# A change to a kernel

A Trainium2 kernel in raw Bass. Each change is traced through the code before it is run; then its result is given, and at the end why.

## The inputs

From the reference program:

~~~python
D_MODEL = 1024
BATCH = 1
SEQ = 256
DEPTH = 2
N_MOD = 6
EPS = 1e-6
SSM_EXPAND = 2
SSM_D_INNER = SSM_EXPAND * D_MODEL
SSM_HEAD_DIM = 64
SSM_HEADS = SSM_D_INNER // SSM_HEAD_DIM
SSM_GROUPS = 4
SSM_STATE = 128
SSM_CONV = 4
SSM_CHUNK = 128
SSM_CONV_DIM = SSM_D_INNER + 2 * SSM_GROUPS * SSM_STATE
ATT_HEAD_DIM = 64
ATT_KV_HEADS = D_MODEL // ATT_HEAD_DIM
ATT_PATTERNS = ((128, 1), (512, 4), (2048, 16))
ATT_GROUPS = len(ATT_PATTERNS)
ATT_Q_HEADS = ATT_GROUPS * ATT_KV_HEADS
ATT_WIDTH = ATT_KV_HEADS * ATT_HEAD_DIM
REL_BUCKETS = 32
REL_MAX_DIST = 2048
HY_SIZES = (SSM_D_INNER, SSM_CONV_DIM, SSM_HEADS, ATT_Q_HEADS * ATT_HEAD_DIM, ATT_WIDTH, ATT_WIDTH)
HY_SPLITS = tuple(int(v) for v in np.cumsum(HY_SIZES)[:-1])
HY_IN_DIM = sum(HY_SIZES)
HY_OUT_DIM = SSM_D_INNER + ATT_WIDTH
CONV_WIDTH = 31
FFN_HIDDEN = -(-8 * D_MODEL // (3 * 256)) * 256
N_EVEN = (DEPTH + 1) // 2
N_ODD = DEPTH // 2
GRID_W = 64
CTX_LEN = 256
N_MIXERS = 2
NORM_EPS = 1e-6
def setup_inputs(seed=0):
    out = dict(first_inputs(seed))
    for name, value in second_inputs(seed + 1).items():
        if name != "x":
            out[name + "_2"] = value
    return out
def setup_inputs(seed=0):
    import zlib
    import numpy as np
    out = dict(_drawn_inputs(seed))
    spreads = {}
    factors = {'hy_conv_b': 8.0,
     'hy_d_skip': 3.451,
     'hy_ssm_norm_g': 4.3,
     'rel_table': 8.0,
     'cv_b_pw1': 8.0,
     'cv_b_dw': 7.63,
     'cv_ln_g': 4.998,
     'cv_ln_b': 8.0,
     'cv_b_pw2': 8.0,
     'norm_g_2': 3.548,
     'rwkv_w1_2': 8.0,
     'rwkv_w2_2': 8.0,
     'rwkv_a0_2': 8.0,
     'rwkv_k_k_2': 3.28,
     'rwkv_k_a_2': 3.434,
     'rwkv_lnx_g_2': 7.622,
     'rwkv_lnx_b_2': 8.0,
     'mla_q_norm_g_2': 8.0,
     'mla_w_qb_2': 3.243,
     'mla_kv_norm_g_2': 8.0}
    for name, (base, spread) in spreads.items():
        noise = np.random.default_rng([zlib.crc32(name.encode()), seed]).standard_normal(out[name].shape)
        drawn = base * np.exp(spread * noise) if base else spread * noise
        out[name] = __import__('jax').numpy.asarray(drawn.astype(out[name].dtype))
    for name, factor in factors.items():
        out[name] = (out[name] * factor).astype(out[name].dtype)
    return out
~~~

## The kernel

This version passes the check below. Parts that the changes do not touch are left out, as marked.

~~~python
import math
from contextlib import ExitStack
import numpy as np
import concourse.bass as bass
from concourse import mybir
F32 = mybir.dt.float32
U8 = mybir.dt.uint8
I32 = mybir.dt.int32
ACT = mybir.ActivationFunctionType
ALU = mybir.AluOpType
AX = mybir.AxisListType.X
P = 128
D = 1024
T = 256
KT = D // P
# ... lines 16 to 51 left out
class Steps:
    def __init__(self, eng, sem, done=0):
        self.eng, self.sem, self.done, self.n = eng, sem, done, 0
    def __call__(self, ins):
        self.n += 1
        ins.then_inc(self.sem, 1)
        self.eng.wait_ge(self.sem, self.done + self.n)
# ... lines 59 to 87 left out
def stage_setup(nc, k, a, cvec):
    with ExitStack() as ctx:
        landed = ctx.enter_context(nc.semaphore("setup_landed"))
        silu_done = ctx.enter_context(nc.semaphore("setup_silu"))
        block = ctx.enter_context(nc.Block())
        @block.sync
        def _(sp):
            sp.dma_start(cvec, a["cvec"][:, 0:D].to_broadcast([P, D])).then_inc(landed, 16)
            for n in range(RING):
                sp.dma_start(k.ring[:, n, :], k.stream[n]).then_inc(k.slot_landed[n], 16)
            sp.dma_start(k.par[:], a["par"]).then_inc(landed, 16)
            sp.dma_start(k.con[:], a["con"]).then_inc(landed, 16)
            sp.dma_start(k.x[:], a["xt"]).then_inc(k.x_landed, 16)
            sp.wait_ge(landed, 48)
        @block.scalar
        def _(act):
            act.wait_ge(landed, 48)
            nc.scalar.activation(cvec, cvec, ACT.Silu).then_inc(silu_done, 1)
# ... lines 106 to 109 left out
        block = ctx.enter_context(nc.Block())
        @block.sync
        def _(sp):
            load_ahead(k, sp, first, RING)
            sp.wait_ge(k.x_landed, 16)
        @block.vector
        def _(dve):
            for j in range(RING):
                wait_slot(k, dve, first + j)
                w = k.ring[:, (first + j) % RING, :]
                for q in range(4):
                    c = 4 * j + q
                    wt = w[:, q * D:(q + 1) * D]
                    ins = mod_tile(nc, wt, wt, vec, out[:, c:c + 1], bias[:, c:c + 1])
                ins.then_inc(k.slot_used, 1)
def keep_warm(k, pe, bank, n):
    for _ in range(n):
# ... lines 127 to 129 left out
def stage_norms(nc, k, jobs, nt, width, name):
    count = len(jobs)
    with ExitStack() as ctx:
# ... lines 133 to 135 left out
        summed = ctx.enter_context(nc.semaphore("norm_summed"))
        step = ctx.enter_context(nc.semaphore("norm_step"))
        rooted = ctx.enter_context(nc.semaphore("norm_rooted"))
        block = ctx.enter_context(nc.Block())
        half = nt // 2
        @block.scalar
        def _(act):
# ... lines 143 to 148 left out
            for n, (src, scale, bias, dst) in enumerate(jobs):
                if bias is not None:
                    act.wait_ge(step, count + 2 * n + 2)
                    for i in range(1, nt, 2):
                        nc.scalar.activation(dst[:, i, :], sq[:, n, i, :], ACT.Identity, bias=bias[:, i:i + 1],
                                             scale=scale[:, i:i + 1])
        @block.tensor
        def _(pe):
            keep_warm(k, pe, 7, 2)
            for n in range(count):
                for i in range(nt):
                    if i == 0:
                        pe.wait_ge(squared, 2 * n + 1)
                    if i == half:
                        pe.wait_ge(squared, 2 * n + 2)
                    mm = pe.matmul(k.psum[n][:, 0:width], const(k, "ones"), sq[:, n, i, :], start=(i == 0),
                                   stop=(i == nt - 1))
                mm.then_inc(summed, 1)
            keep_warm(k, pe, 7, 7 if nt == KT else 4)
# ... lines 168 to 187 left out
        block = ctx.enter_context(nc.Block())
        @block.vector
        def _(dve):
            for out, sc, g in pairs:
                nc.vector.scalar_tensor_tensor(out, sc, 1.0, g, ALU.add, ALU.mult)
# ... lines 193 to 220 left out
        block = ctx.enter_context(nc.Block())
# ... lines 222 to 226 left out
        def _(sp):
            sp.dma_start(wdt[:], a["wdt"]).then_inc(wdt_landed, 16)
            sp.dma_start(rel[:], a["rel_table"]).then_inc(bias_in, 16)
            sp.dma_start(onehot[:], a["bias_onehot"]).then_inc(bias_in, 16)
            sp.dma_start(neg[:], a["bias_neg"]).then_inc(bias_in, 16)
            load_ahead(k, sp, first, NFIRST)
            sp.wait_ge(bias_masked, 1)
            sp.dma_start(table.ap(), flat[:]).then_inc(bias_kept, 16)
            sp.wait_ge(bias_kept, 16)
        @block.gpsimd
        def _(pool):
            pool.dma_start(mod_w, a["mod_rest"][0]).then_inc(mod_landed, 16)
            for j in range(1, NPIECE):
                pool.wait_ge(mod_half, j)
                pool.dma_start(mod_w, a["mod_rest"][j]).then_inc(mod_landed, 16)
# ... lines 242 to 302 left out
        def _(act):
            for n in range(NFIRST):
                for p in turns(n):
                    for e in range(2):
                        act.wait_ge(conv_summed, 2 * p + e + 1)
                        nc.scalar.activation(y[:, 2 * p + e + ST_XS, :], acc[:, e, :], ACT.Silu).then_inc(conv_stored, 1)
                act.wait_ge(k.slot_used, first + n + 1)
                nc.scalar.copy(y[:, place(n) + 2:place(n) + 4, :],
                               k.psum[2 * (n % 2) + 1].rearrange("p (i t) -> p i t", i=2)).then_inc(stored_act, 1)
DT, DA, ACS, TOTAL, DT_END = range(5)
def stage_ssm(nc, k, a, h, y, dtok, vec, table, bias_landed):
    first = FIRST["hyin"] + NFIRST
    NT = 40
    with ExitStack() as ctx:
        def sb(name, shape):
            return ctx.enter_context(nc.sbuf_tensor("ssd_" + name, shape, F32))
# ... lines 319 to 333 left out
        landed, done, summed, dt_ready, hd_ready = (sem(n) for n in ("headrow_landed", "dt_act", "dt_summed", "dt_ready",
                                                                     "hd_ready"))
        dt_step = sem("dt_step")
        turned, rows_up = sem("turned"), sem("rows_up")
# ... lines 338 to 345 left out
        block = ctx.enter_context(nc.Block())
# ... lines 347 to 355 left out
        def _(sp):
            sp.dma_start(hrow[:], a["headrow"].rearrange("p (r h) -> p r h", r=2)).then_inc(landed, 16)
            load_ahead(k, sp, first, NT // 4)
            sp.wait_ge(gated, 4)
            for i in range(3):
                load_bias(sp, y, table, bias_landed, i)
        @block.gpsimd
        def _(pool):
            for j in range(NPIECE, 16):
                if j > NPIECE:
                    pool.wait_ge(mod_half, j - NPIECE)
                pool.dma_start(mod_w, a["mod_rest"][j]).then_inc(mod_landed, 16)
        @block.tensor
        def _(pe):
# ... lines 370 to 394 left out
            def rows(g, b):
# ... lines 396 to 432 left out
            pe.matmul(k.psum[1][:, 0:64], const(k, "ones"), hd[:, DA, :], start=True, stop=True).then_inc(summed, 1)
# ... lines 434 to 458 left out
        def _(dve):
# ... lines 460 to 472 left out
            dve.wait_ge(done, 2)
# ... lines 474 to 477 left out
            dve.wait_ge(done, 3)
# ... lines 479 to 485 left out
            dve.wait_ge(done, 1)
# ... lines 487 to 489 left out
            dve.wait_ge(summed, 1)
            s(nc.vector.tensor_copy(hd[:, ACS, :], k.psum[0][:, 0:64]))
            s(nc.vector.tensor_tensor(w[:, BACK, :], k.psum[1][:, 0:64], hd[:, ACS, :], ALU.subtract))
            dve.wait_ge(done, 4)
            nc.vector.tensor_tensor(hd[:, DT_END, :], hd[:, DT, :], w[:, EXPD, :], ALU.mult).then_inc(hd_ready, 1)
            for g in range(4):
                bt, ct, xs, hv = group(g)
                dve.wait_ge(turned, g + 1)
# ... lines 498 to 515 left out
                for b in range(4):
# ... lines 517 to 519 left out
                    nc.vector.tensor_tensor(seg[:, b, :, :], seg[:, b, :, :], cb[:, b // 2, :].unsqueeze(
                        1).to_broadcast([P, 4, P]), ALU.mult).then_inc(weighted, 1)
                for half in range(2):
                    dve.wait_ge(rowed, g * 2 + (half + 1))
                    nc.vector.tensor_tensor(cdec[:, half, :, :], cdec[:, half, :, :], ct[:, P:2 * P].unsqueeze(
                        1).to_broadcast([P, 4, P]), ALU.mult).then_inc(cdone, 1)
# ... lines 526 to 549 left out
        def _(act):
            def store(t):
# ... lines 552 to 562 left out
                nc.scalar.copy(dst, k.psum[6 + pair % 2].rearrange("p (i t) -> p i t", i=2)).then_inc(stored, 1)
            act.wait_ge(landed, 16)
            nc.scalar.activation(w[:, AROW, 0:HEADS], hrow[:, 1, :], ACT.Exp).then_inc(done, 1)
            act.wait_ge(dt_step, 2)
            nc.scalar.activation(w[:, EXPD, :], w[:, ABS, :], ACT.Exp, scale=-1.0).then_inc(done, 1)
            act.wait_ge(dt_step, 3)
            nc.scalar.activation(w[:, LOG1, :], w[:, ONEP, :], ACT.Ln).then_inc(done, 1)
# ... lines 570 to 575 left out
            nc.scalar.activation(w[:, EXPD, :], w[:, BACK, :], ACT.Exp).then_inc(done, 1)
# ... lines 577 to 584 left out
            for g in range(4):
# ... lines 586 to 595 left out
                nc.scalar.copy(state[:], k.psum[3][:]).then_inc(state_down, 1)
# ... lines 597 to 618 left out
def stage_attention(nc, k, a, y, table, bias_landed, gain):
    NQ, NPAIR = 3 * P, 8
    first = FIRST["hyout"]
    with ExitStack() as ctx:
        def sb(name, shape):
            return ctx.enter_context(nc.sbuf_tensor("att_" + name, shape, F32))
# ... lines 625 to 634 left out
        exped, normed, turned, p_down = (sem(n) for n in ("exped", "normed", "turned", "p_down"))
# ... lines 636 to 638 left out
        block = ctx.enter_context(nc.Block())
        def rows(e):
# ... lines 641 to 644 left out
        def _(sp):
            for i in range(3, NPAIR):
                sp.wait_ge(early_biased, 2 * (i - 2))
                load_bias(sp, y, table, bias_landed, i)
            load_ahead(k, sp, first, 4)
        @block.tensor
        def _(pe):
# ... lines 652 to 686 left out
            def turn(i):
                for e in range(2):
# ... lines 689 to 696 left out
                    mm.then_inc(turned, 1)
# ... lines 698 to 725 left out
        def _(dve):
            s = Steps(dve, step)
            def biased(i, e, late):
                if late:
                    dve.wait_ge(late_scored, i + 1)
                    src = k.banks[:, 1024 * e:1024 * e + 3 * T].rearrange("p (g v) -> p g v", g=3)
                    dst, lo, n = prob[:, i % 2, e, :, 0:T], 0, T
                else:
                    dve.wait_ge(early_scored, i + 1)
                    src = k.psum[4 + e][:, 0:NQ].rearrange("p (g v) -> p g v", g=3)
                    dst, lo, n = prob[:, i % 2, e, :, T:NQ], 1, P
                nc.vector.tensor_tensor_reduce(dst, src, bias[i % 3][:, e, :, 0:n], -0.125, 3e38, ALU.add, ALU.min,
                                               stat[:, i, e, lo:lo + 1]).then_inc(
                                                   late_biased if late else early_biased, 1)
            def norm(i):
                for e in range(2):
# ... lines 742 to 746 left out
                    if i >= 2:
                        dve.wait_ge(turned, 2 * (i - 2) + e + 1)
# ... lines 749 to 755 left out
            for i in range(NPAIR + 2):
                if i < NPAIR:
                    dve.wait_ge(bias_landed[i % 3], 96 * (i // 3 + 1))
                    if i >= 2:
                        dve.wait_ge(turned, 2 * (i - 1))
# ... lines 761 to 777 left out
        def _(act):
            def exps(i):
                for e in range(2):
                    for late in (True, False):
                        lo, n0, n1 = (0, 0, T) if late else (1, T, NQ)
                        act.wait_ge(late_biased if late else early_biased, 2 * i + e + 1)
                        p = prob[:, i % 2, e, :, n0:n1]
                        nc.scalar.activation(p, p, ACT.Exp, bias=stat[:, i, e, lo:lo + 1], scale=-1.0,
                                             accum_out=stat[:, i, e, 2 + lo:3 + lo]).then_inc(exped, 1)
            def probs(i):
                for e in range(2):
                    act.wait_ge(turned, 2 * i + e + 1)
                    if i >= 2:
                        act.wait_ge(o_up, i - 1)
                    nc.scalar.copy(ptok[:, i % 2, e, :], k.psum[6 + e][:, 0:NQ]).then_inc(p_down, 1)
# ... lines 793 to 801 left out
def stage_out(nc, k, first, rhs, gain, ahead=RING):
    groups = 2
    per = -(-len(rhs) // KT)
    with ExitStack() as ctx:
        done = ctx.enter_context(nc.semaphore("out_done"))
        block = ctx.enter_context(nc.Block())
        @block.sync
        def _(sp):
            load_ahead(k, sp, first, groups * per - RING + ahead)
# ... lines 811 to 825 left out
        def _(dve):
            for grp in range(groups):
                dve.wait_ge(k.slot_used, first + (grp + 1) * per)
                for i in range(4):
                    m = grp * 4 + i
                    nc.vector.scalar_tensor_tensor(k.x[:, m, :], k.psum[m][:, 0:T], gain[:, m:m + 1], k.x[:, m, :],
                                                   ALU.mult, ALU.add)
def stage_ffn(nc, k, h, up, down, gain, which, mods, cvec, vectors, bias, ahead=RING):
# ... lines 834 to 836 left out
    with ExitStack() as lay:
        hid = lay.enter_context(nc.sbuf_tensor(f"ffn_hidden{which}", [P, FT, T], F32))
        with ExitStack() as ctx:
            gate = ctx.enter_context(nc.sbuf_tensor(f"ffn_gate{which}", [P, 2, 512], F32))
# ... lines 841 to 858 left out
            def _(sp):
                sp.dma_start(vec[:].rearrange("p v n -> p (v n)"), cvec.to_broadcast([P, nv * D])).then_inc(
                    vec_landed, 16)
                load_ahead(k, sp, up, count)
            @block.gpsimd
            def _(pool):
                for n in range(2):
                    pool.dma_start(mod_w[:, n, :], mods[n]).then_inc(mod_landed[n], 16)
                def load(j, t):
                    pool.wait_ge(mod_summed, t * RING + (j + 1))
                    pool.dma_start(mod_w[:, j % 2, :], mods[t * RING + (j + 2)]).then_inc(mod_landed[j % 2], 16)
                with pool.Fori(0, turns) as t:
                    for j in range(RING):
                        load(j, t)
                for j in range(turns * RING, NM - 2):
                    load(j, 0)
            @block.tensor
            def _(pe):
                rhs = [h[:, kt, :] for kt in range(KT)]
                def one(j, t):
                    pe.wait_ge(stored, t * RING + (j + 1))
                    b = 2 * (j % 2)
                    outs = [k.psum[b + i // 2][:, (i % 2) * T:(i % 2 + 1) * T] for i in range(4)]
                    slot_products(k, pe, up + j, t, rhs, outs).then_inc(k.slot_used, 1)
                over_slots(pe, one)
            @block.scalar
            def _(act):
                act.wait_ge(vec_landed, 16)
                nc.scalar.activation(vec[:], vec[:], ACT.Silu).then_inc(vec_ready, 1)
                def one(j, t):
                    act.wait_ge(k.slot_used, t * RING + (up + j + 1))
                    act.wait_ge(stored, t * RING + (j + 1))
                    nc.scalar.activation(gate[:, j % 2, :], k.psum[2 * (j % 2)][:], ACT.Silu).then_inc(gated, 1)
                over_slots(act, one)
            @block.vector
            def _(dve):
# ... lines 895 to 908 left out
                def one(j, t):
# ... lines 910 to 914 left out
                    nc.vector.tensor_tensor(hid[:, bass.ds(t * 8 + 2 * j, 2), :].rearrange("p a t -> p (a t)"),
                                            gate[:, j % 2, :], k.psum[2 * (j % 2) + 1][:], ALU.mult).then_inc(
# ... lines 917 to 919 left out
def stage_conformer(nc, k, a, h):
# ... lines 921 to 923 left out
    with ExitStack() as lay:
# ... lines 925 to 928 left out
        with ExitStack() as ctx:
# ... lines 930 to 936 left out
            step = ctx.enter_context(nc.semaphore("cv_step"))
# ... lines 938 to 940 left out
            def _(sp):
                load_ahead(k, sp, first, NS)
                sp.dma_start(k.ctx[:], a["ctxt"]).then_inc(ctx_landed, 16)
                sp.wait_ge(ctx_landed, 16)
            @block.gpsimd
            def _(pool):
                nc.gpsimd.memset(u[:, :, 0:PAD], 0.0).then_inc(padded, 1)
                for n, i in enumerate(ON_PE):
                    nc.gpsimd.tensor_tensor(
                        diag[:, n, :, :], const(k, "ident").unsqueeze(1).to_broadcast([P, TAPS, P]),
                        row(k, "dw", i * (TAPS + 1), TAPS).unsqueeze(2).to_broadcast([P, TAPS, P]),
                        ALU.mult).then_inc(diag_made, 1)
# ... lines 953 to 968 left out
            def _(act):
                for j in range(NS):
                    act.wait_ge(k.slot_used, first + j + 1)
                    for i in range(2):
                        m = 2 * j + i
                        nc.scalar.activation(sig[:, m, :], k.psum[2 * j + 1][:, i * T:(i + 1) * T], ACT.Sigmoid,
                                             bias=row(k, "pw1b", 8 + m)).then_inc(sigmoid, 1)
                for n, i in enumerate(ON_PE):
                    act.wait_ge(convolved, n + 1)
                    nc.scalar.activation(v[:, i, :], k.psum[2 * n][:, 0:T], ACT.Identity,
                                         bias=row(k, "dw", i * (TAPS + 1) + TAPS))
            @block.vector
            def _(dve):
                done = 0
                U = 5
                def gate(tiles):
# ... lines 985 to 989 left out
                def convolve(tiles, done):
# ... lines 991 to 995 left out
                    dve.wait_ge(step, done + g)
                    with dve.Fori(0, PAD // U) as t:
                        s = Steps(dve, step, t * (U * g) + (done + g))
                        for j in range(U):
# ... lines 1000 to 1005 left out
                            dve.wait_ge(step, s.done + s.n)
# ... lines 1007 to 1010 left out
                done = convolve([0, 1], done)
                gate(range(2, KT))
                dve.wait_ge(gated, KT)
                done = convolve([2, 3], done)
                convolve([4], done)
        with ExitStack() as ctx:
# ... lines 1017 to 1020 left out
            summed = ctx.enter_context(nc.semaphore("cv_summed"))
            step = ctx.enter_context(nc.semaphore("cv_lnstep"))
# ... lines 1023 to 1026 left out
            def _(pe):
                for i in range(KT):
                    mm = pe.matmul(k.psum[0][:, 0:T], const(k, "ones"), v[:, i, :], start=(i == 0), stop=(i == 7))
                mm.then_inc(meant, 1)
                keep_warm(k, pe, 2, 4)
                pe.wait_ge(squared, 1)
                for i in range(KT):
                    mm = pe.matmul(k.psum[1][:, 0:T], const(k, "ones"), sq[:, i, :], start=(i == 0), stop=(i == 7))
                mm.then_inc(summed, 1)
                keep_warm(k, pe, 2, 9)
            @block.vector
            def _(dve):
# ... lines 1039 to 1043 left out
                dve.wait_ge(summed, 1)
# ... lines 1045 to 1050 left out
            def _(act):
                act.wait_ge(centred, 1)
                nc.scalar.activation(sq[:], v[:], ACT.Square).then_inc(squared, 1)
                act.wait_ge(step, 2)
                nc.scalar.activation(mean[:, 1, :], mean[:, 1, :], ACT.Sqrt).then_inc(rooted, 1)
                act.wait_ge(scaled, 1)
                for i in range(KT):
                    nc.scalar.activation(u[:, i, PAD:], v[:, i, :], ACT.Silu, bias=row(k, "lnb", i),
                                         scale=row(k, "lng", i))
# ... lines 1060 to 1064 left out
            def _(sp):
                load_ahead(k, sp, first, 2)
            @block.tensor
            def _(pe):
                rhs = [u[:, kt, PAD:] for kt in range(KT)]
                for j in range(2):
                    outs = [k.psum[4 * j + i][:, 0:T] for i in range(4)]
                    slot_products(k, pe, first + j, 0, rhs, outs).then_inc(k.slot_used, 1)
            @block.scalar
            def _(act):
                for m in range(KT):
                    act.wait_ge(k.slot_used, first + m // 4 + 1)
                    nc.scalar.activation(v[:, m, :], k.psum[m][:, 0:T], ACT.Identity,
                                         bias=row(k, "pw2b", m)).then_inc(biased, 1)
            @block.vector
            def _(dve):
                for m in range(KT):
                    dve.wait_ge(biased, m + 1)
                    nc.vector.scalar_tensor_tensor(k.x[:, m, :], v[:, m, :], k.mod[:, 64 + m:65 + m], k.x[:, m, :],
                                                   ALU.mult, ALU.add)
# ... lines 1085 to 1088 left out
MLA_SCALE = 1.0 / math.sqrt(96.0)
def mod2(k, layer, part, ctx=False):
    c = 24 * layer + part
    return k.next_mod[:, int(ctx), c:c + 8]
def stage_rwkv_in(nc, k, a, h, lora, rkv, mixes):
    R, K, V, G, W, A = range(6)
    HALF = KT // 2
    with ExitStack() as ctx:
        def sb(name, *shape):
            return ctx.enter_context(nc.sbuf_tensor(name, [P, *shape], F32))
# ... lines 1099 to 1103 left out
        step, ends, summed, lora_up, proj_up, evac = (
# ... lines 1105 to 1110 left out
        block = ctx.enter_context(nc.Block())
# ... lines 1112 to 1115 left out
        def _(sp):
            sp.dma_start(w1[:], a["lora_in"]).then_inc(k.w1_landed, 16)
            sp.dma_start(w0, a["rkvg"][0:3, 0].rearrange("j p c m -> p j c m")).then_inc(w0_landed, 16)
            for j in (K, R, V, G):
                for half in range(2):
                    at = slice(HALF * half, HALF * half + HALF)
                    sp.wait_ge(mixed[j], HALF * (half + 1))
                    sp.dma_start(mixes[j, :, at, :], place[j][:, at, :]).then_inc(dumped, 16)
            sp.wait_ge(dumped, 128)
        @block.gpsimd
        def _(pool):
            nc.gpsimd.tensor_copy(xs[:, :, 0:1], hs[:, :, 1:2])
            nc.gpsimd.tensor_copy(xs[:, :, T - 1:T], hs[:, :, T - 2:T - 1]).then_inc(ends, 1)
            for n, j in enumerate((V, G)):
                for kt in range(KT):
                    pool.wait_ge(scaled, KT * n + kt + 1)
                    nc.gpsimd.tensor_tensor(place[j][:, kt, :], place[j][:, kt, :], h[:, kt, :], ALU.add).then_inc(
                        mixed[j], 1)
        @block.vector
        def _(dve):
            s = Steps(dve, step)
            for half in range(2):
# ... lines 1138 to 1141 left out
                nc.vector.scalar_tensor_tensor(xs[:, at, :], xs[:, at, :], 0.5, hs[:, at, :], ALU.mult,
                                               ALU.subtract).then_inc(summed, 1)
                dve.wait_ge(summed, half + 1)
# ... lines 1145 to 1170 left out
        def _(act):
            act.wait_ge(lora_up, 1)
            for d in range(2):
                rows = slice(64 * d, 64 * d + 64)
                nc.scalar.activation(lora[rows, 0, :], k.psum[0][rows, :], ACT.Tanh)
            act.wait_ge(lora_up, 2)
            for d in range(2):
                rows = slice(64 * d, 64 * d + 64)
                nc.scalar.copy(lora[rows, 1, :], k.psum[1][rows, :])
            act.wait_ge(summed, 2)
            for j in (V, G):
                for kt in range(KT):
                    nc.scalar.activation(place[j][:, kt, :], xx[:, kt, :], ACT.Copy, scale=row(k, "mu", 8 * j + kt)).then_inc(
# ... lines 1184 to 1237 left out
def stage_rwkv_scan(nc, k, a, lora, rkv, mixes, xa, o):
# ... lines 1239 to 1255 left out
    with ExitStack() as ctx:
# ... lines 1257 to 1267 left out
        def sb(name, *shape):
            return ctx.enter_context(nc.sbuf_tensor("rw_" + name, [P, *shape], F32))[:]
# ... lines 1270 to 1283 left out
        ATb, Xb, outer = sb("at", LCH, LCH), sb("x", LCH // 2, LCH), sb("outer", 144)
# ... lines 1285 to 1351 left out
            def _(sp):
                sp.dma_start(starts, a["chunk_starts"]).then_inc(consts, 16)
                sp.dma_start(gmask, a["gram_mask"]).then_inc(consts, 16)
                sp.dma_start(sel[0:8, :], a["head_sel"]).then_inc(consts, 16)
                sp.dma_start(half2, a["half_masks"]).then_inc(consts, 16)
                sp.wait_ge(consts, 64)
            @block.vector
            def _(dve):
                nc.vector.memset(er.rearrange("p (c s) -> p c s", s=LCH)[:, :, LCH - 1], 1.0)
                nc.vector.memset(en.rearrange("p (c s) -> p c s", s=LCH)[:, :, LCH - 1], 1.0)
                nc.vector.memset(eps, GN_EPS)
                kas = row(k, "rw", 0, 9 * KT).rearrange("p (n j) -> p n j", j=9)[:, :, KA]
                nc.vector.tensor_scalar(omka, kas, -1.0, 1.0, ALU.mult, ALU.add)
                nc.vector.scalar_tensor_tensor(cen, headones, -1.0 / 64, ident, ALU.mult, ALU.add)
        block = ctx.enter_context(nc.Block())
# ... lines 1367 to 1439 left out
        def _(pe):
# ... lines 1441 to 1482 left out
            def turned(out, src):
# ... lines 1484 to 1697 left out
        def _(act):
            def turned_in(ap):
                return ap.rearrange("p (c s) -> p c s", s=LCH)
            def exponents(n, d):
# ... lines 1702 to 1720 left out
                nc.scalar.activation(kd[:, d, :], av[:, d, :], ACT.Identity, bias=omka[:, n:n + 1],
                                     scale=par(n, KA)).then_inc(exps_done, 1)
            for item in items:
                kind, n = item[0:2]
                if kind == "kk" and item[2] == 0:
# ... lines 1726 to 1729 left out
                    nc.scalar.activation(sq, kx(n), ACT.Square, scale=par(n, KK_)).then_inc(sq_done, 1)
# ... lines 1731 to 1734 left out
                elif kind == "kk" and item[2] == 1:
# ... lines 1736 to 1738 left out
                    nc.scalar.copy(kstT[0:8, :], bank(*item)[0:8, 0:P]).then_inc(kkt_down, 1)
# ... lines 1740 to 1774 left out
                elif kind == "akv":
# ... lines 1776 to 1780 left out
                    nc.scalar.copy(KP[d][:, :, e, :], bank(*item).rearrange("p (c v) -> p c v", v=64)).then_inc(
                        akv_down, 1)
                elif kind == "pq":
# ... lines 1784 to 1787 left out
                    nc.scalar.copy(dst, bank(*item).rearrange("p (c b v) -> p c b v", c=4, b=2)).then_inc(pq_down, 1)
                elif kind == "gr":
# ... lines 1790 to 1793 left out
                    for h in range(2):
                        dst = GR[n % 2][d].rearrange("p (c h) v -> p c h v", h=2)[:, 4 * half:4 * half + 4, h, :]
                        nc.scalar.copy(dst, bank(*item, h)[:, 0:384].rearrange("p (c v) -> p c v", c=4)).then_inc(
# ... lines 1797 to 1813 left out
                elif kind == "rows":
# ... lines 1815 to 1819 left out
                    nc.scalar.copy(rkv[:, n % 2, item[2], :], k.psum[PROJ]).then_inc(proj_done, 1)
                elif kind == "read" and item[2] == 2:
# ... lines 1822 to 1824 left out
                    nc.scalar.activation(rst, bank(*item)[:, 0:8], ACT.Sqrt, bias=eps, scale=1.0 / 64).then_inc(
                        var_down, 1)
                elif kind == "read" and item[2] == 3:
# ... lines 1828 to 1830 left out
                    nc.scalar.copy(rstT[0:8, :], bank(*item)[0:8, 0:P]).then_inc(yt_down, 1)
        @block.vector
        def _(dve):
# ... lines 1834 to 1872 left out
            for item in items:
# ... lines 1874 to 1889 left out
                elif kind == "gram":
# ... lines 1891 to 1896 left out
                    for e in range(2):
                        v.tensor_tensor(BG[n % 3][d][:, :, e, 64:128], bank(*item, e).rearrange(
                            "p (c v) -> p c v", c=8), gmask.unsqueeze(1).to_broadcast([P, 8, 64]), ALU.mult).then_inc(
# ... lines 1900 to 1912 left out
                elif kind == "chain" and item[2] < NCK - 1:
# ... lines 1914 to 1916 left out
                    v.tensor_tensor(U[:, (c + 1) % 2, :, :], k.psum[c % 2][:, 0:P].rearrange("p (d v) -> p d v", d=2),
                                    lam[:, n % 4, :, c + 1:c + 2].to_broadcast([P, 2, 64]), ALU.mult).then_inc(u_done, 1)
# ... lines 1919 to 1955 left out
def second_block(nc, k, a):
# ... lines 1957 to 1959 left out
    with ExitStack() as lay:
        lora = lay.enter_context(nc.sbuf_tensor("lora", [P, 2, 512], F32))
        rkv = lay.enter_context(nc.sbuf_tensor("rkv", [P, 2, 3, 512], F32))
        with nc.sbuf_tensor("h_both", [P, KT, 512], F32) as h:
# ... lines 1964 to 1971 left out
def stage_mla_in(nc, k, a, h, rope, qc, kvc, kpe, gate):
    first = FIRST["mlain"]
    X = slice(T, 2 * T)
    with ExitStack() as ctx:
        turned = ctx.enter_context(nc.sbuf_tensor("kpe_turned", [P, T], F32))
        act_evac = ctx.enter_context(nc.semaphore("mlain_act_evac"))
        step = ctx.enter_context(nc.semaphore("mlain_step"))
        b = k.psum
        block = ctx.enter_context(nc.Block())
        @block.sync
        def _(sp):
            load_ahead(k, sp, first, 4)
        @block.tensor
        def _(pe):
# ... lines 1986 to 1998 left out
            for j in range(2):
                wait_slot(k, pe, first + 2 + j)
                if j == 1:
                    pe.wait_ge(act_evac, 2)
# ... lines 2003 to 2006 left out
        def _(act):
            act.wait_ge(k.slot_used, first + 1)
            nc.scalar.copy(qc[:, 0:2, :].rearrange("p i t -> p (i t)"), b[0][:]).then_inc(act_evac, 1)
            nc.scalar.copy(qc[:, 2, :], b[1][:, 0:T]).then_inc(act_evac, 1)
            act.wait_ge(k.slot_used, first + 2)
            for i in range(2):
                nc.scalar.copy(kvc[:, i, :], b[3 + i][:])
            for j in range(2):
                act.wait_ge(k.slot_used, first + 3 + j)
                for i in range(2):
                    nc.scalar.activation(gate[:, 4 * j + 2 * i:4 * j + 2 * i + 2, :].rearrange("p i t -> p (i t)"),
                                         b[(6, 0)[j] + i][:], ACT.Silu)
        @block.vector
        def _(dve):
            s = Steps(dve, step)
            dve.wait_ge(k.slot_used, first + 2)
            nc.vector.tensor_copy(kpe[:, 0:T], b[2][:, 0:T])
# ... lines 2024 to 2036 stand in the diff
        def _(sp):
            load_ahead(k, sp, first, 3)
        @block.tensor
        def _(pe):
            w = k.ring[:, first % RING, :]
            wait_slot(k, pe, first)
            for m in range(8):
                for kt in range(2):
                    mm = pe.matmul(b[m][:], w[:, kt * D + m * P:kt * D + (m + 1) * P], kvc[:, kt, :],
                                   start=(kt == 0), stop=(kt == 1))
                mm.then_inc(done, 1)
# ... lines 2048 to 2053 stand in the diff
                                       start=(kt == 0), stop=(kt == 1))
                    mm.then_inc(done, 1)
            for sl, (lo, tiles, banks) in enumerate((((0, D), 8, range(0, 4)), ((0, 512), 8, range(4, 8)))):
                wait_slot(k, pe, first + 1 + sl)
                w = k.ring[:, (first + 1 + sl) % RING, :]
                for m in range(tiles):
                    bk = banks[m // 2]
                    if m % 2 == 0:
                        pe.wait_ge(dve_evac, bk + 1)
                    for kt in range(3):
                        if sl == 0:
                            at = kt * D + m * P
                        else:
                            at = (m // 4) * 1536 + kt * 512 + (m % 4) * P
                        mm = pe.matmul(b[bk][:, (m % 2) * T:(m % 2 + 1) * T], w[:, at:at + P], qc[:, kt, :],
                                       start=(kt == 0), stop=(kt == 2))
                if sl == 0:
# ... lines 2071 to 2087 stand in the diff
                    nc.vector.tensor_copy(v[:, c, n * 512:(n + 1) * 512], b[2 * c + n][:]).then_inc(dve_evac, 1)
            dve.wait_ge(k.slot_used, first + 3)
            cos, sin = (rope[:, i:i + 1, :].to_broadcast([P, 2, T]) for i in range(2))
            for i in range(2):
                nc.vector.tensor_tensor(qp[:, 2 * i:2 * i + 2, :], b[4 + i][:].rearrange("p (i t) -> p i t", i=2),
                                        cos, ALU.mult)
# ... lines 2094 to 2103 stand in the diff
            return ctx.enter_context(nc.sbuf_tensor("mla_" + name, shape, F32))
        def sem(name):
            return ctx.enter_context(nc.semaphore("mla_" + name))
        prob = sb("prob", [P, 8, 2 * T])
        stat = sb("stat", [P, 2 * PAIRS, 3])
        ptok = sb("ptok", [P, 4, 2 * T])
        scored, maxed, exped, normed, turned, p_down, o_up, o_down, step = (sem(n) for n in (
            "scored", "maxed", "exped", "normed", "turned", "p_down", "o_up", "o_down", "step"))
        ident = const(k, "ident")
# ... lines 2113 to 2120 stand in the diff
        def _(pe):
            def scores(w):
                i, q0 = w // 2, (w % 2) * P
# ... lines 2124 to 2134 stand in the diff
                    n = 2 * w + e
                    pe.wait_ge(normed, n + 1)
                    if w >= 1:
                        pe.wait_ge(p_down, n - 1)
                    for c in range(4):
                        mm = pe.transpose(k.psum[4 + e][:, c * P:(c + 1) * P], prob[:, n % 8, c * P:(c + 1) * P],
                                          ident)
                    mm.then_inc(turned, 1)
            def values(w):
# ... lines 2144 to 2147 left out
                for c in range(4):
                    for e in range(2):
                        n = 2 * w + e
                        mm = pe.matmul(k.psum[6 + w % 2][head_rows(e), 0:P],
# ... lines 2152 to 2163 left out
        def _(act):
            for w in range(PAIRS + TURN_LAG):
                for e in range(2):
                    if w < PAIRS:
                        n = 2 * w + e
                        act.wait_ge(maxed, n + 1)
                        if n >= 8:
                            act.wait_ge(turned, n - 7)
                        nc.scalar.activation(prob[:, n % 8, :], score_bank(w, e)[:], ACT.Exp,
                                             bias=stat[:, n, 0:1], accum_out=stat[:, n, 1:2]).then_inc(exped, 1)
                    if w >= TURN_LAG:
                        n = 2 * (w - TURN_LAG) + e
                        act.wait_ge(turned, n + 1)
                        if n >= 4:
                            act.wait_ge(o_up, n // 2 - 1)
                        nc.scalar.copy(ptok[:, n % 4, :], k.psum[4 + e][:]).then_inc(p_down, 1)
        @block.vector
        def _(dve):
            s = Steps(dve, step)
# ... lines 2183 to 2189 left out
            def output(w):
                i, q0 = w // 2, (w % 2) * P
                dve.wait_ge(o_up, w + 1)
                nc.vector.tensor_tensor(gate[:, i, q0:q0 + P], k.psum[6 + w % 2][:, 0:P], gate[:, i, q0:q0 + P],
                                        ALU.mult).then_inc(o_down, 1)
            for w in range(PAIRS + VALUE_LAG + 1):
                if w < PAIRS:
                    for e in range(2):
                        n = 2 * w + e
                        dve.wait_ge(scored, n + 1)
                        nc.vector.tensor_reduce(stat[:, n, 0:1], score_bank(w, e)[:], AX, ALU.max,
# ... lines 2201 to 2205 left out
def stage_mla(nc, k, a):
    with ExitStack() as lay:
        def sb(name, shape):
            return lay.enter_context(nc.sbuf_tensor("mla_" + name, shape, F32))
        rope = sb("rope", [P, 2, T])
        qc, kvc, kpe, gate = sb("qc", [P, 3, T]), sb("kvc", [P, 2, 512]), sb("kpe", [P, 512]), sb("gate", [P, KT, T])
        with nc.semaphore("mla_consts") as landed, nc.Block() as block:
            @block.sync
            def _(sp):
                sp.dma_start(rope[:], a["rope"].rearrange("p (i t) -> p i t", i=2)).then_inc(landed, 16)
                sp.wait_ge(landed, 16)
        with ExitStack() as inner:
            h = inner.enter_context(nc.sbuf_tensor("mla_h", [P, KT, 512], F32))
            stage_norms(nc, k, [(k.ctx[:], k.gain[:, 24:32], mod2(k, 1, SH, True), h[:, :, 0:T]),
                                (k.x[:], k.gain[:, 16:24], mod2(k, 1, SH), h[:, :, T:2 * T])], KT, T, "mla")
# ... lines 2221 to 2229 stand in the diff
        k = Core()
        k.stream = a["stream"]
        k.ring = top.enter_context(nc.sbuf_tensor("ring", [P, RING, SLOT], F32))
        k.par = top.enter_context(nc.sbuf_tensor("par", [P, NPAR], F32))
        k.con = top.enter_context(nc.sbuf_tensor("con", [P, NCON], F32))
        k.x = top.enter_context(nc.sbuf_tensor("x", [P, KT, T], F32))
        k.ctx = top.enter_context(nc.sbuf_tensor("ctx", [P, KT, T], F32))
# ... lines 2237 to 2256 left out
        def _(sp):
            sp.sem_clear(range(k.first_stage_sem, 256))
def stage_store(nc, k, out):
    with nc.semaphore("out_stored") as stored, nc.Block() as block:
        @block.sync
        def _(sp):
            sp.dma_start(out, k.x[:]).then_inc(stored, 16)
            sp.wait_ge(stored, 16)
def first_block(nc, k, a):
    with ExitStack() as lay:
        h = lay.enter_context(nc.sbuf_tensor("h", [P, KT, T], F32))
        with nc.sbuf_tensor("y", [P, NY, T], F32) as y:
# ... lines 2269 to 2276 left out
        stage_ffn(nc, k, h, FIRST["up0"], FIRST["down0"], k.mod[:, 40:48], 0, a["mod_stream"][0], a["cvec"][:, 0:D], [k.mod[:, 48:96]],
# ... lines 2278 to 2283 left out
        stage_ffn(nc, k, h, FIRST["up1"], FIRST["down1"], k.mod[:, 88:96], 1, a["mod_stream"][1],
                  a["cvec"][:, D:3 * D], [k.next_mod[:, 0, :], k.next_mod[:, 1, :]], row(k, "modb0", 0, 48), ahead=0)
# ... lines 2286 to 2297 left out
def _slots(w, groups=None):
    kk, n = w.shape
    kslots, nslots = -(-kk // D), -(-n // 512)
    full = np.zeros((kslots * D, nslots * 512), w.dtype)
    full[:kk, :n] = w
    return full.reshape(kslots, KT, P, nslots, 512).transpose(3, 0, 2, 1, 4).reshape(-1, P, SLOT)
def _pairs(a, b, width=256):
    n = a.shape[1] // width
    both = np.stack([a.reshape(D, n, width), b.reshape(D, n, width)], 2)
    return both.reshape(D, 2 * a.shape[1])
# ... lines 2308 to 2312 left out
def _turned(w):
    n = w.shape[1] // P
    return w.T.reshape(n // 4, 4, P, D).transpose(0, 2, 1, 3).reshape(n // 4, P, SLOT)
def lay_stream(i):
    s = [_turned(i["ada_w"][0][:, :2 * D]), None, _slots(i["hy_w_out"][0])[[0, 1, 3, 4, 2, 5]],
# ... lines 2318 to 2321 left out
    s[1] = _slots(np.concatenate([w[:, DI:DI + CONV_DIM], w[:, :DI], w[:, DI + CONV_DIM + HEADS:]], 1))
    w = i["mla_w_in_2"][0]
    qc, kvc, kpe, gate = w[:, :384], w[:, 384:640], w[:, 640:672], w[:, 672:]
    swapped = np.concatenate([kpe[:, 16:], kpe[:, :16]], 1)
    s += [_slots(np.concatenate([qc] + [kpe] * 4, 1)), _slots(np.concatenate([kvc] + [swapped] * 4, 1)),
# ... lines 2327 to 2333 stand in the diff
          _one_slot([_cols(qr.reshape(384, 512)),
                     _cols(np.concatenate([qr[:, :, 16:], qr[:, :, :16]], 2).reshape(384, 512))]),
          _slots(i["mla_w_out_2"][0])]
    stream = np.concatenate(s, 0)
    assert stream.shape == (NSLOTS, P, SLOT), (stream.shape, NSLOTS)
# ... lines 2339 to 2361 left out
def constants():
# ... lines 2363 to 2377 left out
    out["chunk_starts"] = np.broadcast_to((np.arange(512) % 32 != 0), (P, 512)).astype(f32).copy()
# ... lines 2379 to 2383 left out
    out["rope"] = np.tile(np.concatenate([np.concatenate([cos, cos]), np.concatenate([-sin, sin])], 1), (4, 1))
    return out
def lay_inputs(i):
    def tokens(x):
        return _cols(np.ascontiguousarray(x.reshape(T, D).T))
# ... lines 2389 to 2391 left out
    rest = _turned(i["ada_w"][0][:, 2 * D:])
    out["mod_rest"] = rest.reshape(-1, P, 2, SLOT // 2).transpose(0, 2, 1, 3).reshape(-1, P, SLOT // 2)
    out["mod_stream"] = np.stack([_turned(i["ada_w"][1]), np.concatenate([_turned(m) for m in i["mod_w_2"]], 0)], 0)
    out["cvec"] = np.concatenate([i["c"].reshape(1, D), i["c_2"].reshape(1, D), i["c_ctx_2"].reshape(1, D)], 1)
# ... lines 2396 to 2401 left out
    out["rwout"] = i["rwkv_w_out_2"][0].reshape(KT, P, D)
# ... lines 2403 to 2419 left out
~~~

## The check

Each version is built for the chip and then run in the instruction-level simulator with its race detector on. The run must end, and the outputs must be finite and agree with the reference within bounds. A version can fail by a data race, a semaphore race, a deadlock, NaN or inf, wrong values, a read of memory that it has not written, or a refusal by the build. The simulator fills memory that was never written with NaN and refuses most reads of bytes that still belong to an earlier tile. The race detector takes semaphore waits and drains, with what follows from them, as order. Queue order serves between TensorE's matmuls and transposes, except in the row-tile case below; on another engine it does not order a compute instruction's write after an earlier compute instruction's read, whatever the distance. It also counts as data races, when nothing orders them, two engines on one PSUM bank and 32-partition quadrant, reads included; two matmuls from different row tiles of one tiling mode into one bank and quadrant; and two Pool instructions in which different Q7 cores both read or both write the same 16 partitions, the cores being counted from each operand's start partition. A wait on an engine's compute instruction covers its earlier compute instructions. Most reads of SBUF or PSUM bytes last written under another tensor's name are refused, padding included.

## Change 1, to the kernel above

~~~diff
--- before.py
+++ after.py
@@ -2024,13 +2024,17 @@
             nc.vector.tensor_tensor(kpe[:, X], b[2][:, X], rope[:, 0, :], ALU.mult)
             s(nc.vector.tensor_tensor(turned[:], b[5][:, X], rope[:, 1, :], ALU.mult))
             nc.vector.tensor_tensor(kpe[:, X], kpe[:, X], turned[:], ALU.add)
-def stage_mla_up(nc, k, rope, qc, kvc, kn, v, qn, qp):
+ROPE_ROWS = ((1, 1, 0), (1, 0, 32), (0, 0, 64), (0, 1, 96))
+def stage_mla_up(nc, k, rope, qc, kvc, kpe, keys, v, queries, qp):
     first = FIRST["mlab"]
     with ExitStack() as ctx:
         turned = ctx.enter_context(nc.sbuf_tensor("qp_turned", [P, 4, T], F32))
         act_evac = ctx.enter_context(nc.semaphore("mlaup_act"))
         dve_evac = ctx.enter_context(nc.semaphore("mlaup_dve"))
         done = ctx.enter_context(nc.semaphore("mlaup_pe"))
+        keys_dve = ctx.enter_context(nc.semaphore("mlaup_keys_dve"))
+        summed = ctx.enter_context(nc.semaphore("mlaup_summed"))
+        pool_step = ctx.enter_context(nc.semaphore("mlaup_pool"))
         b = k.psum
         block = ctx.enter_context(nc.Block())
         @block.sync
@@ -2048,6 +2052,7 @@
             for c in range(4):
                 for n in range(2):
                     pe.wait_ge(act_evac, 2 * c + n + 1)
+                    pe.wait_ge(keys_dve, 2 * c + n + 1)
                     for kt in range(2):
                         mm = pe.matmul(b[2 * c + n][:], kvc[:, kt, c * P:(c + 1) * P],
                                        w[:, 2 * D + kt * D + n * 512:2 * D + kt * D + (n + 1) * 512],
@@ -2071,17 +2076,32 @@
                     mm.then_inc(k.slot_used, 2)
                 else:
                     mm.then_inc(k.slot_used, 1)
+        @block.gpsimd
+        def _(pool):
+            s = Steps(pool, pool_step)
+            for e, rows in ((0, slice(64, P)), (1, slice(0, 64))):
+                s(nc.gpsimd.tensor_copy(keys[rows, e, :, :], kpe[rows, :].unsqueeze(1).to_broadcast([64, KT, 512])))
+            for e, odd, lo in ROPE_ROWS:
+                s(nc.gpsimd.memset(queries[lo:lo + 32, e, 1 - odd::2, :], 0.0))
         @block.scalar
         def _(act):
             for m in range(8):
                 act.wait_ge(done, m + 1)
-                nc.scalar.copy(kn[:, m, :], b[m][:]).then_inc(act_evac, 1)
+                nc.scalar.copy(keys[0:64, 0, m, :], b[m][0:64, :]).then_inc(act_evac, 1)
             act.wait_ge(k.slot_used, first + 2)
             for i in range(4):
-                nc.scalar.activation(qn[:, 2 * i:2 * i + 2, :].rearrange("p i t -> p (i t)"), b[i][:], ACT.Copy,
-                                     scale=MLA_SCALE)
+                for e in range(2):
+                    rows = slice(64 * e, 64 * e + 64)
+                    nc.scalar.activation(queries[rows, e, 2 * i:2 * i + 2, :].rearrange("p i t -> p (i t)"), b[i][rows, :],
+                                         ACT.Copy, scale=MLA_SCALE)
+            act.wait_ge(summed, 1)
+            for e, odd, lo in ROPE_ROWS[0:2]:
+                nc.scalar.activation(queries[lo:lo + 32, e, odd::2, :], qp[lo:lo + 32, :, :], ACT.Copy, scale=MLA_SCALE)
         @block.vector
         def _(dve):
+            for m in range(8):
+                dve.wait_ge(done, m + 1)
+                nc.vector.tensor_copy(keys[64:P, 1, m, :], b[m][64:P, :]).then_inc(keys_dve, 1)
             for c in range(4):
                 for n in range(2):
                     dve.wait_ge(done, 8 + 2 * c + n + 1)
@@ -2094,10 +2114,11 @@
                 nc.vector.tensor_tensor(turned[:, 2 * i:2 * i + 2, :], b[6 + i][:].rearrange(
                     "p (i t) -> p i t", i=2), sin, ALU.mult).then_inc(dve_evac, 1)
             dve.wait_ge(dve_evac, 10)
-            nc.vector.tensor_tensor(qp[:], qp[:], turned[:], ALU.add).then_inc(dve_evac, 1)
-            dve.wait_ge(dve_evac, 11)
-            nc.vector.tensor_scalar(qp[:], qp[:], MLA_SCALE, None, ALU.mult)
-def stage_mla_attention(nc, k, kn, v, qn, qp, kpe, gate):
+            nc.vector.tensor_tensor(qp[:], qp[:], turned[:], ALU.add).then_inc(summed, 1)
+            dve.wait_ge(summed, 1)
+            for e, odd, lo in ROPE_ROWS[2:4]:
+                nc.vector.tensor_scalar(queries[lo:lo + 32, e, odd::2, :], qp[lo:lo + 32, :, :], MLA_SCALE, None, ALU.mult)
+def stage_mla_attention(nc, k, keys, v, queries, gate):
     PAIRS, TURN_LAG, VALUE_LAG = 16, 2, 3
     with ExitStack() as ctx:
         def sb(name, shape):
@@ -2113,8 +2134,6 @@
         block = ctx.enter_context(nc.Block())
         def head_rows(e):
             return slice(64 * e, 64 * e + 64)
-        def rope_rows(i, e):
-            return slice(64 * e + 32 * (i % 2), 64 * e + 32 * (i % 2) + 32)
         def score_bank(w, e):
             return k.psum[2 * (w % 2) + e]
         @block.tensor
@@ -2124,11 +2143,7 @@
                 if w >= 2:
                     pe.wait_ge(exped, 2 * (w - 1))
                 for e in range(2):
-                    r = head_rows(e)
-                    pe.matmul(score_bank(w, e)[:], qn[r, i, q0:q0 + P], kn[r, i, :], start=True, stop=False)
-                for e in range(2):
-                    r = rope_rows(i, e)
-                    pe.matmul(score_bank(w, e)[:], qp[r, i // 2, q0:q0 + P], kpe[r, :], start=False,
+                    pe.matmul(score_bank(w, e)[:], queries[:, e, i, q0:q0 + P], keys[:, e, i, :], start=True,
                               stop=True).then_inc(scored, 1)
             def turn(w):
                 for e in range(2):
@@ -2221,9 +2236,10 @@
             stage_mla_in(nc, k, a, h, rope, qc, kvc, kpe, gate)
         stage_norm(nc, k, qc[:], 3, T, row(k, "qg", 0, 3), None, qc, "mlaq")
         stage_norm(nc, k, kvc[:], 2, 512, row(k, "kvg", 0, 2), None, kvc, "mlakv")
-        kn, v, qn, qp = sb("kn", [P, KT, 512]), sb("vt", [P, 4, D]), sb("qn", [P, KT, T]), sb("qp", [P, 4, T])
-        stage_mla_up(nc, k, rope, qc, kvc, kn, v, qn, qp)
-        stage_mla_attention(nc, k, kn, v, qn, qp, kpe, gate)
+        keys, v, queries, qp = sb("keys", [P, 2, KT, 512]), sb("vt", [P, 4, D]), sb("queries", [P, 2, KT, T]), sb(
+            "qp", [P, 4, T])
+        stage_mla_up(nc, k, rope, qc, kvc, kpe, keys, v, queries, qp)
+        stage_mla_attention(nc, k, keys, v, queries, gate)
         stage_out(nc, k, FIRST["mlaout"], [gate[:, i, :] for i in range(KT)], mod2(k, 1, GT))
 def build(nc, a, out):
     with ExitStack() as top:
@@ -2327,7 +2343,7 @@
           _slots(gate)]
     kvb = i["mla_w_kvb_2"][0].reshape(256, 16, 2, 64)
     qb = i["mla_w_qb_2"][0].reshape(384, 16, 96)
-    rope_order = [4 * t + j for t in range(4) for j in (0, 2, 1, 3)]
+    rope_order = [4 * t + j for t in range(4) for j in (3, 1, 0, 2)]
     qr = qb[:, rope_order, 64:]
     s += [_one_slot([_cols(kvb[:, :, 0].reshape(256, 1024)), _cols(kvb[:, :, 1].reshape(256, 1024))]),
           _one_slot([_cols(qb[:, :, :64].reshape(384, 1024))]),
~~~

### Trace

1. The hunks, in order.
- `ROPE_ROWS`; `stage_mla_up` takes `kpe, keys, queries`; new semaphores `keys_dve`, `summed`, `pool_step`.
- TensorE adds `pe.wait_ge(keys_dve, 2 * c + n + 1)` before the value matmuls into `b[2c+n]`.
- New Pool stream: two copies of `kpe` into `keys`, four memsets of `queries`, each through `Steps`.
- ScalarE: key evacuation shrinks to `b[m][0:64]`; `queries[rows, e, ...]` replaces `qn`; two rope copies after `summed`.
- VectorE: new copies `b[m][64:P]` into `keys[64:P, 1, m, :]`; the `qp` add increments `summed`; two rope writes into `queries`.
- Attention: `rope_rows` goes; one 128-row matmul per `e` with `start=True, stop=True`.
- `keys` [P,2,8,512] and `queries` [P,2,8,256] replace `kn`, `qn`; `rope_order` becomes (3,1,0,2).

2. PSUM, key phase. `done` reaches m+1 after the second matmul into `b[m]`. ScalarE reads partitions 0-63 (quadrants 0, 1) and VectorE 64-127 (quadrants 2, 3) of the same bank. Do they collide? The Trainium skill, PSUM — Partial Sum Buffer, reports that different quadrants of one bank run clean, and the check counts bank and quadrant. TensorE rewrites bank 2c+n after `act_evac` and `keys_dve` both reach 2c+n+1: bank 0 at 1, bank 3 at 4, bank 7 at 8. Each semaphore has one incrementing engine in order of m. Both readers are covered.

3. PSUM, query phase. Value evacuation waits `done >= 9..16` and raises `dve_evac` to 1..8. Slot 0 matmuls into bank bk wait `dve_evac >= bk+1`, as do banks 4-7. ScalarE reads banks 0-3 after `slot_used >= first+2`, VectorE banks 4-7 after `first+3`; disjoint banks. `dve_evac` count: 8 plus 2 from the `turned` writes is 10, matching `dve.wait_ge(dve_evac, 10)`. The removed wait on 11 is replaced by `dve.wait_ge(summed, 1)`, and ScalarE has its own `act.wait_ge(summed, 1)` before reading `qp`. No cycle: VectorE's key copies need only `done <= 8`, which TensorE gives without waiting on VectorE.

4. Who writes `keys`. e=0: ScalarE rows 0:64, Pool rows 64:128. e=1: Pool rows 0:64, VectorE rows 64:128. All 8 tiles and 512 columns are covered, regions disjoint. `kpe` was written in `stage_mla_in`, columns 0:T and X, an earlier block. Pool input and output start on the same partition (64, then 0), each a 64-partition SBUF operand, no PSUM. The dims after dim 0 are steps within the row.

5. Pool against Pool. The cores are counted from each operand's start partition, so the copy at partition 64 and the copy at partition 0 use different partitions, while the memsets at 0, 32, 64, 96 start elsewhere again. `Steps.__call__` does `then_inc` then `wait_ge(sem, done + n)` after every instruction, values 1..6, so each of the six is ordered after the one before.

6. Who writes `queries`, partitions by e and tile i.
- ScalarE scaled copies: `rows = slice(64e, 64e+64)`: e=0 rows 0:64, e=1 rows 64:128, tiles 0..7.
- (1,1,0): rope e=1 rows 0:32, tiles `1::2` = 1,3,5,7 (ScalarE); memset `0::2`.
- (1,0,32): rope e=1 rows 32:64, even tiles (ScalarE); memset odd.
- (0,0,64): rope e=0 rows 64:96, even tiles (VectorE); memset odd.
- (0,1,96): rope e=0 rows 96:128, odd tiles (VectorE); memset even.
Precedence of `1 - odd::2`: start is `1 - odd`, step 2. Each rope destination is [32,4,256], equal to `qp[lo:lo+32, :, :]`. Does an unordered memset overlap a rope write? They share partitions and interleave by tile: memset bytes of (1,1,0) lie at element offsets 2048+256·{0,2,4,6}, rope bytes at 2048+256·{1,3,5,7}. The byte sets are disjoint, though the spans overlap and no semaphore orders Pool with ScalarE or VectorE. The check defines a race as two accesses to the same memory; these are not the same bytes. Every element of `queries` is written exactly once.

7. Head mapping. `kvb[:, :, 0].reshape(256, 1024)` puts head 2m in rows 0:64 of tile m and head 2m+1 in rows 64:128; `qb[:, :, :64]` does the same. So (i, e) is head 2i+e. `qp` tile t, 32-row block j, holds head 4t+(3,1,0,2)[j].
- Rows 0:32: head 4t+3, goes to e=1, i=2t+1: 2(2t+1)+1 = 4t+3.
- Rows 32:64: head 4t+1, e=1, i=2t: 4t+1.
- Rows 64:96: head 4t, e=0, i=2t: 4t.
- Rows 96:128: head 4t+2, e=0, i=2t+1: 4t+2.
All four agree, for t=0 (3,1,0,2) through t=3 (15,13,12,14). `[kpe] * 4` and the `np.tile(..., (4, 1))` of `rope` repeat the 32 rows four times, so each block meets the same rotated key. For e=0, i=0 the product sums rows 0:64 (nope·nope), 64:96 (rope·kpe), 96:128 (0·finite kpe = 0). `MLA_SCALE` is applied once on each part: `qp` is no longer scaled in place, and the four rope copies each scale.

8. Operand legality. The rope copies cover 32 partitions starting at 0, 32 (ScalarE) and 64, 96 (VectorE), input and output on the same start, single SBUF input with an immediate scalar. The `rearrange("p i t -> p (i t)")` of `queries[rows, e, 2i:2i+2, :]` merges adjacent dims of steps 256 and 1. The score matmul has stationary [128,128], moving [128,512], output 512 fp32, one bank.

9. Attention. `scored` is still incremented once per e, so n+1 = 2w+e+1 is met: 1, 2 for w=0; 31, 32 for w=15. The removed matmuls carried no waits; `pe.wait_ge(exped, 2 * (w - 1))` stays ahead of the bank reuse. `start=True` on a whole bank per matmul leaves no shared group. The row-tiled score matmuls disappear, which removes a source of conflict. The writes to `keys` and `queries` by Pool, ScalarE and VectorE reach TensorE across the block boundary; Pool's last `wait_ge(pool_step, 6)` confirms its final memset before its stream ends. The ScalarE and VectorE tail writes carry no increment, and the barrier at block exit is not in the printed lines.

10. Space. Growth per partition: `keys` 32 KiB against 16, `queries` 16 against 8, total +24 KiB. Live at attention: rope 2, qc 3, kvc 4, kpe 2, gate 8, keys 32, vt 16, queries 16, qp 4, prob 16, ptok 8, stat 0.4: about 111.4 KiB. Top level: `slot_used` waits and `_slots` give SLOT = 4096 fp32 = 16 KiB; `t * 8 + 2 * j` per RING trip indicates RING = 4, so 64 KiB; x 8, ctx 8. Sum about 191.4 KiB. The Trainium skill, SBUF — State Buffer, gives about 208 KiB usable, leaving roughly 16 KiB for `par`, `con` and the mod vectors, whose sizes are left out. The total cannot be closed from the printed lines.

11. Weighing. No printed line shows a certain fault. The riskiest new access is VectorE's read of `b[m][64:P]` beside ScalarE's read and before TensorE's rewrite, closed by the quadrant split and `pe.wait_ge(keys_dve, 2 * c + n + 1)`. Next come the interleaved memsets, closed by disjoint bytes. The open items are the SBUF total after +24 KiB, which would be a build refusal, and the Pool broadcast operand. The forecast is a pass.

Verdict before the run: it passes the check (chance of passing: 70 in 100).

### Result

The version passed the check. It also gave the right result on a Trainium2 chip.

## Why change 1 passed

A near version failed with a data race:

~~~text
RaceCondition: Serialization hazard (Pool instruction with Q7 core 2 writing SBUF partitions 32-47 then Pool instruction with Q7 core 0 writing SBUF partitions 32-47): the earlier instruction is Pool instruction #539 and engine Pool is only synchronized with Pool instructions through #537 when the current instruction issues; two Q7 cores both reading, or both writing, the same 16 SBUF partitions at the same time can corrupt data and hang the Pool engine (seen on trn2 hardware). Make the Pool engine wait for the earlier instruction's completion before it issues the current one.
Earlier instruction:
[cut]
~~~

From that version to this one:

~~~diff
--- before.py
+++ after.py
@@ -2035,4 +2035,5 @@
         keys_dve = ctx.enter_context(nc.semaphore("mlaup_keys_dve"))
         summed = ctx.enter_context(nc.semaphore("mlaup_summed"))
+        pool_step = ctx.enter_context(nc.semaphore("mlaup_pool"))
         b = k.psum
         block = ctx.enter_context(nc.Block())
@@ -2078,8 +2079,9 @@
         @block.gpsimd
         def _(pool):
+            s = Steps(pool, pool_step)
             for e, rows in ((0, slice(64, P)), (1, slice(0, 64))):
-                nc.gpsimd.tensor_copy(keys[rows, e, :, :], kpe[rows, :].unsqueeze(1).to_broadcast([64, KT, 512]))
+                s(nc.gpsimd.tensor_copy(keys[rows, e, :, :], kpe[rows, :].unsqueeze(1).to_broadcast([64, KT, 512])))
             for e, odd, lo in ROPE_ROWS:
-                nc.gpsimd.memset(queries[lo:lo + 32, e, 1 - odd::2, :], 0.0)
+                s(nc.gpsimd.memset(queries[lo:lo + 32, e, 1 - odd::2, :], 0.0))
         @block.scalar
         def _(act):
~~~

The most fragile place is the new Pool stream in `stage_mla_up`. Its six instructions start at partitions 64, 0, 0, 32, 64 and 96. The rule comes from the message and the check: two Pool instructions in which different Q7 cores write the same 16 partitions need a wait or a drain between them, cores being counted from each operand's start partition.

The message names core 2 and then core 0 writing partitions 32-47. Core 0 there means a start at 32: the memset for `(1, 0, 32)`. Core 2 means a start at 0 reaching past 32: of the six, only the copy with `rows = slice(0, 64)` does that. The tensors differ (`keys`, `queries`), so disjoint bytes do not help. `s = Steps(pool, pool_step)` closes it: every `s(...)` increments `pool_step` and waits, values 1 to 6.

The Trainium skill, GPSIMD Engine Reference, agrees that consecutive Pool instructions are no barrier between cores. The message reports corruption and hangs seen on trn2; no chip run of the near version is shown.

In the conformer stage, the Pool `memset` of `u` and the `diag` products go unwaited, but all their writes start at partition 0, so each partition keeps its core.

The trace in hindsight. The forecast was right. Step 5 decided it: the `Steps` waits, 1..6, order all six Pool instructions. Step 5's "use different partitions" holds for the two copies; the real clash was copy against memset, which its waits also cover. Step 11 ranked the PSUM reads riskiest and named the Pool memsets and the broadcast operand, but not the order between Q7 cores. Step 5 is false where it says that the memsets "start elsewhere again": those at 0 and 64 start where the copies start, and all four write partitions that a copy also writes. Step 6 says that the check defines a race by shared memory; the check gives no such definition and counts Pool core clashes whatever the bytes.

Step 10 rested on an inferred RING = 4 and left-out sizes of `par` and `con`; step 9 on the unprinted block-exit ordering. The result settles the SBUF total, the broadcast operand, the interleaved memsets under the detector, and, by the chip run, the head mapping.

To carry over. When a change adds Pool instructions whose operands start at different partitions, count cores from each start partition and find any 16 partitions that two cores both write or both read, even in different tensors. Each such pair needs a completion wait or a drain on the Pool engine between the two.
